# Two transformer-style blocks with attention, gated convolution and retention mixers

A Trainium2 kernel in raw Bass, and a series of changes to it. Each change is traced through the code, then its result is given.

The kernel keeps activations feature-major in SBUF (`X`, `H`) and uses one large tensor `A` as an arena whose column ranges are assigned by hand and reused from phase to phase. Python loops append closures to one queue per engine; `E.op` and `E.dma` return a semaphore name and count, and later operations receive these tokens as their waits. Weight blocks stream through a four-slot `ring` from the SP queue, and each slot is reloaded only after the last matmul that read it. Matmuls fill eight PSUM banks taken in turn, and `release` records which reads must finish before a bank's next first matmul. Attention units are generators that `pipeline` interleaves, and `E.fence` separates phases that reuse arena columns.

## The inputs

The reference program's inputs, by name, type and shape:

~~~text
x: float32 [1, 256, 1024]
mem: float32 [1, 256, 1024]
norm_mix: float32 [2, 1024]
w_in: float32 [2, 1024, 8004]
rel_bias_a: float32 [2, 8, 320]
lambda_vecs: float32 [2, 4, 64]
subln_b: float32 [2, 128]
w_up_a: float32 [2, 512, 1024]
w_up_b: float32 [2, 512, 1024]
w_up_c: float32 [2, 512, 1024]
w_out: float32 [2, 1024, 1024]
norm_cross: float32 [2, 1024]
w_q_x: float32 [2, 1024, 256]
w_kv_x: float32 [2, 1024, 512]
w_o_x: float32 [2, 256, 1024]
norm_ffn: float32 [2, 1024]
w_gu: float32 [2, 1024, 5632]
w_down: float32 [2, 2816, 1024]
mem_norm: float32 [1024]
final_norm: float32 [1024]
c_2: float32 [1, 1024]
ctx_2: float32 [1, 256, 1024]
c_ctx_2: float32 [1024]
w_mod_2: float32 [2, 1024, 9216]
b_mod_2: float32 [2, 9216]
norm_gain_2: float32 [2, 3, 1024]
ffn_a_in_2: float32 [2, 1024, 5632]
ffn_a_out_2: float32 [2, 2816, 1024]
ffn_b_in_2: float32 [2, 1024, 5632]
ffn_b_out_2: float32 [2, 2816, 1024]
even_in_2: float32 [1, 1024, 3072]
even_out_2: float32 [1, 1024, 1024]
na_q_gain_2: float32 [1, 64]
na_k_gain_2: float32 [1, 64]
na_rpb_2: float32 [1, 8, 15, 31]
hy_conv_w_2: float32 [1, 3, 1536]
hy_conv_b_2: float32 [1, 1536]
hy_fw1_2: float32 [1, 17, 64]
hy_fb1_2: float32 [1, 64]
hy_fw2_2: float32 [1, 64, 64]
hy_fb2_2: float32 [1, 64]
hy_fw3_2: float32 [1, 64, 64]
hy_fb3_2: float32 [1, 64]
hy_fw4_2: float32 [1, 64, 1024]
hy_freq_2: float32 [1, 64]
hy_bias_2: float32 [1, 512]
ret_in_2: float32 [1, 1024, 6144]
ret_out_2: float32 [1, 2048, 1024]
ret_logit_f_2: float32 [1, 4]
ret_logit_b_2: float32 [1, 4]
~~~

## The kernel

This version passes the check below. Parts that the changes do not touch are left out, as marked.

~~~python
import math
from contextlib import ExitStack
import numpy as np
import concourse.bass as bass
from concourse import mybir
F32 = mybir.dt.float32
ALU = mybir.AluOpType
ACT = mybir.ActivationFunctionType
AX_X = mybir.AxisListType.X
P = 128
NT = 256
EPS = 1e-6
NEG = -1e30
RING = 4
ARENA = 25600
OFF_Q = {"a": 0, "b": 1536, "c": 3072}
OFF_QI, OFF_KI, OFF_WI, OFF_G = 4608, 4864, 4928, 4932
def column_layout():
    at, n = {}, 0
    for name, width in (
        ("norm_mix", 16), ("norm_cross", 16), ("norm_ffn", 16), ("mem_norm", 8), ("final_norm", 8),
        ("subln", 2), ("c", 16), ("b_mod", 144), ("norm_gain", 48), ("q_gain", 1), ("k_gain", 1),
# ... lines 23 to 28 left out
COLS, NCOLS = column_layout()
def constants():
    f32 = np.float32
    out = {}
    eye = np.eye(128, dtype=f32)
    rot32 = np.zeros((128, 128), f32)
    rot64 = np.zeros((128, 128), f32)
    for m in range(128):
        b, d = m // 64 * 64, m % 64
        rot32[b + (d + 32) % 64, m] = -1.0 if d < 32 else 1.0
        rot64[(m + 64) % 128, m] = -1.0 if m < 64 else 1.0
    heads = np.zeros((128, 128), f32)
    heads[:64, :64] = 1.0 / 64
    heads[64:, 64:] = 1.0 / 64
    out["base"] = np.concatenate([eye, rot32, rot64, heads], axis=1)
    pos = np.arange(NT, dtype=f32)
    inv = (f32(10000.0) ** (-np.arange(0, 64, 2, dtype=f32) / f32(64))).astype(f32)
    ang = (pos[:, None] * inv[None, :]).astype(f32).astype(np.float64)
    pick = np.arange(128) % 32
    out["rope"] = np.concatenate([np.cos(ang).T[pick], np.sin(ang).T[pick]], axis=1).astype(f32)
    inv = (f32(10000.0) ** (-np.arange(64, dtype=f32) / f32(64))).astype(f32)
    t = np.arange(NT)
    pick = np.arange(128) % 64
    parts = []
    for q in ((t // 64).astype(f32), (t % 64).astype(f32)):
        ang = (q[:, None] * inv[None, :]).astype(f32).astype(np.float64)
        parts += [np.cos(ang).T[pick], np.sin(ang).T[pick]]
    out["axial"] = np.concatenate(parts, axis=1).astype(f32)
    def tiled(a):
        return a.reshape(2, 128, -1).transpose(1, 0, 2).reshape(128, -1)
    w = 2.0 * math.pi * (np.arange(NT) + 0.5) / 512.0
    ph = np.arange(NT)[:, None] * w[None, :]
    out["dft"] = np.concatenate(
        [tiled(np.cos(ph)), tiled(np.sin(ph)), tiled(np.cos(ph.T) / 256), tiled(np.sin(ph.T) / 256)], axis=1).astype(f32)
    tl = np.linspace(0.0, 1.0, NT, dtype=f32)[:, None]
    wl = (f32(2.0 * math.pi) * np.arange(NT, dtype=f32)[:, None] / f32(NT)).astype(f32)
    bands = np.linspace(1e-4, 7, 8, dtype=f32)
    bw = (bands * wl).astype(f32).astype(np.float64)
    out["emb"] = np.concatenate([tl, np.cos(bw), -np.sin(bw)], axis=-1).T.astype(f32).copy()
    deltas = np.linspace(math.log(1e-2) / 1.5, math.log(1e-2) / 0.3, 512, dtype=f32)
    out["win"] = tiled(np.exp((-tl * np.abs(deltas)).astype(f32).astype(np.float64))).astype(f32)
    col = np.arange(NT) % 64
    start = np.clip(col - 8, 0, 48)
    inside = (col[None, :] >= start[:, None]) & (col[None, :] < start[:, None] + 16)
    out["namask"] = tiled(np.where(inside, 0.0, NEG).astype(f32))
    j, i = np.arange(NT)[:, None], np.arange(NT)[None, :]
    out["decay"] = np.concatenate([
        tiled(np.maximum(i - j, 0)), tiled(np.maximum(j - i, 0)), tiled(i >= j), tiled(j >= i),
        tiled(256 + i - j), tiled(256 - i + j)], axis=1).astype(f32)
    row = np.zeros((1, 192), f32)
    row[0, :64] = 1.0
    row[0, 128:] = NEG
    out["row"] = row
    return out
class Engines:
    def __init__(self, names, sems):
        self.sems = sems
        self.queue = {n: [] for n in names}
        self.count = {n: 0 for n in sems}
        self.seen = {n: {} for n in names}
# ... lines 89 to 101 left out
    def op(self, eng, fn, *after):
        self.wait(eng, *after)
        self.count[eng] += 1
        self.queue[eng].append(lambda e: fn(e).then_inc(self.sems[eng], 1))
        return (eng, self.count[eng])
    def quiet(self, eng, fn, *after):
        self.wait(eng, *after)
        self.queue[eng].append(fn)
    def dma(self, eng, sem, out, in_, *after):
        self.wait(eng, *after)
        self.count[sem] += 16
        self.queue[eng].append(lambda e: e.dma_start(out, in_).then_inc(self.sems[sem], 16))
        return (sem, self.count[sem])
    def fence(self, names=("pe", "dve", "act", "pool")):
        now = [(n, self.count[n]) for n in names if self.count[n]]
        for n in names:
            self.wait(n, *[t for t in now if t[0] != n or n != "pe"])
    def last(self):
        return [(n, self.count[n]) for n in ("pe", "dve", "act", "pool") if self.count[n]]
def build(nc, io, dbg=None):
    es = ExitStack()
    with es:
        def sb(name, n, parts=P):
            return es.enter_context(nc.sbuf_tensor(name, [parts, n], F32))
        X = sb("X", 8 * 512)
        H = sb("H", 8 * 512)
        ring = [sb(f"ring{i}", 8 * 512) for i in range(RING)]
        A = sb("A", ARENA)
# ... lines 130 to 135 left out
        banks = [es.enter_context(nc.psum_tensor(f"bank{i}", [P, 512], F32)) for i in range(8)]
        names = ["pe", "dve", "act", "pool", "sp"]
        sem_names = ["pe", "dve", "act", "pool"] + [f"w{i}" for i in range(RING)] + [f"d{i}" for i in range(40)]
        sems = {n: es.enter_context(nc.semaphore("s_" + n)) for n in sem_names}
        E = Engines(names, sems)
        next_dma = [0]
        def load(out, in_, *after, eng="act"):
            s = f"d{next_dma[0]}"
            next_dma[0] += 1
            return E.dma(eng, s, out, in_, *after)
        bank_free = [[] for _ in range(8)]
        bank_turn = {}
        def bank(group):
            k = bank_turn.get(group, 0)
            bank_turn[group] = k + 1
            return group[k % len(group)]
        def release(b, *toks):
            bank_free[b] = list(toks)
        ALL = tuple(range(8))
        n_block = [0]
        ring_free = [[] for _ in range(RING)]
        def weights(src, k0, nk, n0, n):
            i = n_block[0] % RING
            n_block[0] += 1
            dst = ring[i][:, 0:nk * n].rearrange("p (c n) -> p c n", c=nk)
            tok = E.dma("sp", f"w{i}", dst,
                        src[k0 * P:(k0 + nk) * P, n0:n0 + n].rearrange("(c p) n -> p c n", p=P), *ring_free[i])
            return i, dst, tok
        def mm(out, lhsT, rhs, start, stop, *after, mark=False):
            fn = lambda e: e.matmul(out, lhsT, rhs, start=start, stop=stop)
            if mark:
                return E.op("pe", fn, *after)
            E.quiet("pe", fn, *after)
        def k_groups(chunks):
            return [(k, min(8, chunks - k)) for k in range(0, chunks, 8)]
        def project_t(src, chunks, n0, ncols, rhs, T, evacuate, *after, group=ALL):
            for b0 in range(0, ncols, 512):
                n = min(512, ncols - b0)
                tiles = n // P
                bs = [bank(group) for _ in range(tiles)]
                for g, (k0, nk) in enumerate(k_groups(chunks)):
                    i, w, wt = weights(src, k0, nk, n0 + b0, n)
                    for m in range(tiles):
                        for c in range(nk):
                            first, last = k0 + c == 0, k0 + c == chunks - 1
                            t = mm(banks[bs[m]][:, 0:T], w[:, c, m * P:(m + 1) * P], rhs(k0 + c), first, last,
                                   wt, list(after), bank_free[bs[m]] if first else None, mark=c == nk - 1)
                        if k0 + nk == chunks:
                            evacuate(b0 // P + m, bs[m], t)
                    ring_free[i] = [t]
        def project_n(src, chunks, n0, ncols, lhs, toks, evacuate, *after, group=ALL):
            for b0 in range(0, ncols, 512):
                n = min(512, ncols - b0)
                i, w, wt = weights(src, 0, chunks, n0 + b0, n)
                for m in range(toks):
                    b = bank(group)
                    for c in range(chunks):
                        t = mm(banks[b][:, 0:n], lhs(c, m), w[:, c, :], c == 0, c == chunks - 1,
                               wt, list(after), bank_free[b] if c == 0 else None, mark=c == chunks - 1)
                    evacuate(b0 // 512, m, b, t)
                ring_free[i] = [t]
        def flip():
            flip.n = getattr(flip, "n", 0) + 1
            return flip.n % 2
        flip_n = [0]
        def copy(out, in_, *after, eng=None):
            if eng is None:
                flip_n[0] += 1
                eng = "act" if flip_n[0] % 2 else "dve"
            if eng == "act":
                return E.op("act", lambda e: e.activation(out, in_, ACT.Copy), *after)
            return E.op("dve", lambda e: e.tensor_copy(out, in_), *after)
        def stt(out, in0, scalar, in1, op0, op1, *after):
            return E.op("dve", lambda e: e.scalar_tensor_tensor(out=out, in0=in0, scalar=scalar, in1=in1, op0=op0, op1=op1), *after)
        def tt(out, in0, in1, op, *after, eng="dve"):
            return E.op(eng, lambda e: e.tensor_tensor(out, in0, in1, op), *after)
        def ts(out, in0, s1, s2, op0, op1, *after):
            if s2 is None:
                return E.op("dve", lambda e: e.tensor_scalar(out, in0, s1, None, op0), *after)
            return E.op("dve", lambda e: e.tensor_scalar(out, in0, s1, s2, op0, op1), *after)
        def act(out, in_, fn, *after, **kw):
            return E.op("act", lambda e: e.activation(out, in_, fn, **kw), *after)
        def memset(out, v, *after, eng="pool"):
            return E.op(eng, lambda e: e.memset(out, v), *after)
        def pipeline(units):
            live = []
            units = list(units)
            while units or live:
                if units:
                    live.append(units.pop(0))
                live = [u for u in live if next(u, StopIteration) is not StopIteration]
        def a3(off, a, b):
            return A[:, off:off + a * b].rearrange("p (a b) -> p a b", a=a)
        def cl(name, i=0, n=1):
            return cols[:, COLS[name] + i:COLS[name] + i + n]
        t_base = load(base[:, :], io["k_base"])
        t_cols = load(cols[:, :], io["p_cols"])
        t_row = load(row[:, :], io["k_row"])
        ident = base[:, 0:128]
        rot32 = base[:, 128:256]
# ... lines 236 to 241 left out
        xl = x3[:, :, 0:NT]
        t_x = load(xl, io["xT"])
        t_ctx = load(x3[:, :, NT:512], io["ctxT"])
        start = [t_base, t_cols, t_row, t_ones, t_eps, t_x, t_ctx]
        for n in ("pe", "dve", "act", "pool"):
            E.wait(n, *start)
        def rstd_of(psum, scale, out, *after):
            t = act(out, psum, ACT.Sqrt, *after, bias=epsc[:, 0:1], scale=scale)
            return E.op("dve", lambda e: e.reciprocal(out, out), t), t
        def rms(x, g, out, sq, rs, T, *after):
            b = bank(ALL)
            for c in range(8):
                t = act(sq[:, c, :], x[:, c, :], ACT.Square, *after)
                tm = mm(banks[b][:, 0:T], ones[:, :], sq[:, c, :], c == 0, c == 7, t, bank_free[b] if c == 0 else None, mark=True)
            tr, tf = rstd_of(banks[b][:, 0:T], 1.0 / 1024, rs, tm)
            release(b, tf)
            for c in range(8):
                if g is None:
                    t = tt(out[:, c, :], x[:, c, :], rs, ALU.mult, tr)
                else:
                    t = stt(out[:, c, :], x[:, c, :], g[:, c:c + 1], rs, ALU.mult, ALU.mult, tr)
            return t
        S_BANKS, T_BANKS, O_BANKS = (0, 1, 2), (3, 4), (5, 6, 7)
        n_unit = [0]
        class Buffers:
            def __init__(self, off, n, size):
                self.off, self.n, self.size = off, n, size
                self.free = [[] for _ in range(n)]
                self.k = 0
            def get(self):
                i = self.k % self.n
                self.k += 1
                return i, A[:, self.off + i * self.size:self.off + (i + 1) * self.size], self.free[i]
        def stat(n=1):
            if n_unit[0] + n > 512:
                n_unit[0] = 0
            k = n_unit[0]
            n_unit[0] += n
            return small[:, k:k + n]
        def scores(b, lhsT, rhs, off, nk, chunked, *after):
            s = banks[b][:, off:off + nk]
            first = off == 0
            t = mm(s, lhsT, rhs, True, not chunked, *after, bank_free[b] if first else None, mark=True)
            if chunked:
                t = mm(s[:, nk - 64:nk], row[:, 0:128], row[:, 128:192], False, True, t, mark=True)
            return t
        def transposed(pbuf, nk, ptb, t_p):
# ... lines 289 to 294 left out
        def attention_unit(q, k, nk, vs, dst, pb, ptb, chunked=False, add=None, after=()):
# ... lines 296 to 298 left out
            yield
            if add is not None:
                sa = banks[b][:, 0:add.shape[-1]]
                t = tt(sa, sa, add, ALU.add, t)
# ... lines 303 to 306 left out
            yield
            i, pbuf, pfree = pb.get()
            p = pbuf[:, 0:nk]
            t = act(p, s, ACT.Exp, t, pfree, bias=nm, scale=0.125, accum_out=rs)
            release(b, t)
            t2 = E.op("dve", lambda e: e.reciprocal(rr, rs), t)
            t = ts(p, p, rr, None, ALU.mult, None, t2)
            yield
            tb, pi, pt, ptfree, t = transposed(p, nk, ptb, t)
            pb.free[i] = [t]
            yield
            t = copy(pt[:, 0:nk], banks[tb][:, 0:nk], t, ptfree)
            release(tb, t)
            yield
            ob = bank(O_BANKS)
            p0 = dst.start_partition if hasattr(dst, "start_partition") and not callable(dst.start_partition) else dst.start_partition()
            o = banks[ob][p0:p0 + 64, 0:P]
            n = nk // P
            for kk in range(n):
                t = mm(o, vs[kk], pt[:, kk * P:(kk + 1) * P], kk == 0, kk == n - 1, t, bank_free[ob] if kk == 0 else None, mark=kk == n - 1)
            ptb.free[pi] = [t]
            yield
            release(ob, copy(dst, o, t))
        Q = {"a": (0, 1024, 2048), "b": (3072, 4096, 5120), "c": (6144, 7168, 8192)}
        QI, KI, WI = 9216, 9728, 9984
        SC, MASK = 10000, 10400
        BIAS = 10800
        OT = {"a": 13872, "b": 14896, "c": 15920}
        PB, PT = 16944, 18480
        ROPE = 20016
        RAW = 20528
        TMP = 21552
        SQ = 22600
        RS = 24700
        MEMN = 0
        rope = A[:, ROPE:ROPE + 512]
        def first_block():
            memn = h3[:, :, NT:512]
            t_mem = load(a3(TMP, 8, 128), io["memT"][:, :, 0:128])
            t_mem2 = load(a3(TMP + 1024, 8, 128), io["memT"][:, :, 128:256])
            for half, t in ((0, t_mem), (1, t_mem2)):
                src = a3(TMP + 1024 * half, 8, 128)
# ... lines 349 to 354 left out
            E.fence()
            copy(xl, h3[:, :, 0:NT], eng="dve")
            E.fence()
        def layer_one(l, memn):
# ... lines 359 to 365 left out
            def keep(off):
                def f(m, b, t):
                    t = copy(A[:, off + m * NT:off + (m + 1) * NT], banks[b][:, 0:NT], t)
                    release(b, t)
                    done.append(t)
                return f
            project_t(io["w_q_x"][l], 8, 0, 256, lambda c: h[:, c, :], NT, keep(qx), t_h)
            project_t(io["w_kv_x"][l], 8, 0, 256, lambda c: memn[:, c, :], NT, keep(kx))
            def keep_v(nb, m, b, t):
                t = copy(A[:, vx + m * 256:vx + (m + 1) * 256], banks[b][:, 0:256], t)
                release(b, t)
                done.append(t)
# ... lines 378 to 380 left out
            for hd in range(4):
                r, p0 = hd // 2, hd % 2 * 64
                for t in range(2):
                    units.append(attention_unit(
                        A[p0:p0 + 64, qx + r * NT + t * P:qx + r * NT + (t + 1) * P],
                        A[p0:p0 + 64, kx + r * NT:kx + (r + 1) * NT], 256,
                        [A[:, vx + m * 256 + hd * 64:vx + m * 256 + hd * 64 + 64] for m in range(2)],
                        A[p0:p0 + 64, ox + r * NT + t * P:ox + r * NT + (t + 1) * P], pb, ptb))
            pipeline(units)
            E.fence()
            def add_x(scale):
                def f(m, b, t):
                    release(b, stt(xl[:, m, :], banks[b][:, 0:NT], scale, xl[:, m, :], ALU.mult, ALU.add, t))
                return f
# ... lines 395 to 401 left out
        def swiglu_in(w, rhs, T, hid, tmp, *after):
            toks = []
            gfree = [[] for _ in range(8)]
            for b0 in range(0, 2816, 512):
                n = min(512, 2816 - b0)
                acts = {}
                def gate(m, b, t, b0=b0):
                    s = (b0 // P + m) % 8
                    th = A[:, tmp + s * T:tmp + (s + 1) * T]
                    t1 = act(th, banks[b][:, 0:T], ACT.Tanh, t, gfree[s], scale=0.5)
                    t2 = stt(th, th, 1.0, banks[b][:, 0:T], ALU.add, ALU.mult, t1)
                    release(b, t2)
                    acts[m] = (s, th, t2)
                def up(m, b, t, b0=b0):
                    s, th, t2 = acts[m]
                    t3 = tt(hid(b0 // P + m), banks[b][:, 0:T], th, ALU.mult, t, t2)
                    release(b, t3)
                    gfree[s] = [t3]
                    toks.append(t3)
                project_t(w, 8, b0, n, rhs, T, gate, *after)
                project_t(w, 8, 2816 + b0, n, rhs, T, up)
            return [toks[-1]]
        def mixing(l, h, w_in):
            t_rope = load(rope, io["k_rope"], E.last()) if l == 0 else load(rope, io["k_rope"], E.last())
            t_rel = load(A[:, BIAS:BIAS + 3072], io["rel"][l], E.last())
            t_h = rms(xl, cl("norm_mix", 8 * l, 8), h, a3(SQ - 2048, 8, NT), A[:, RS:RS + NT], NT)
            allb = A[:, BIAS:BIAS + 3072]
            ts(allb, allb, 8.0, None, ALU.mult, None, t_rel)
            rhs = lambda c: h[:, c, :]
            raw_free = [[] for _ in range(4)]
            tmp_free = [[] for _ in range(2)]
            n_rot = [0]
            ROT_BANKS = (6, 7)
            MM = (0, 1, 2, 3, 4, 5)
            def plain(off):
                def f(m, b, t):
                    release(b, copy(A[:, off + m * NT:off + (m + 1) * NT], banks[b][:, 0:NT], t))
                return f
            def rotary(off):
                def f(m, b, t):
                    i = n_rot[0] % 4
                    j = n_rot[0] % 2
                    n_rot[0] += 1
                    raw = A[:, RAW + i * NT:RAW + (i + 1) * NT]
                    dst = A[:, off + m * NT:off + (m + 1) * NT]
                    tmp = A[:, TMP + j * NT:TMP + (j + 1) * NT]
                    t = act(raw, banks[b][:, 0:NT], ACT.Copy, t, raw_free[i])
                    release(b, t)
                    rb_ = bank(ROT_BANKS)
                    tr = mm(banks[rb_][:, 0:NT], rot32, raw, True, True, t, bank_free[rb_], mark=True)
                    t1 = tt(dst, raw, rope[:, 0:NT], ALU.mult, t, t_rope, eng="pool")
                    t2 = tt(tmp, banks[rb_][:, 0:NT], rope[:, NT:2 * NT], ALU.mult, tr, t_rope, tmp_free[j])
                    release(rb_, t2)
                    t3 = tt(dst, dst, tmp, ALU.add, t1, t2)
                    raw_free[i] = [tr, t1]
                    tmp_free[j] = [t3]
                return f
            def values(off):
                def f(nb, m, b, t):
                    release(b, copy(A[:, off + m * 512:off + (m + 1) * 512], banks[b][:, :], t))
                return f
            lhs = lambda c, m: h[:, c, m * P:(m + 1) * P]
# ... lines 464 to 474 left out
            for m in range(2):
                b = bank(MM)
                for c in range(8):
                    t = mm(banks[b][:, 0:4], lhs(c, m), w[:, c, 320:324], c == 0, c == 7, bank_free[b] if c == 0 else None, mark=c == 7)
                release(b, copy(A[:, WI + m * 4:WI + m * 4 + 4], banks[b][:, 0:4], t, eng="dve"))
            ring_free[i] = [t]
            for br in "abc":
# ... lines 482 to 594 left out
            def all_units():
                yield from chunk_units()
                for hd in range(4):
                    for t in range(2):
                        yield diff_unit(hd, t)
                yield from sparse_units()
# ... lines 601 to 616 left out
            Y, TG = 4096, 6144
# ... lines 618 to 623 left out
                    def gate(m, b, t, br=br):
                        s = (br * 4 + m) % 8
                        g_ = A[:, TG + s * NT:TG + (s + 1) * NT]
                        t = act(g_, banks[b][:, 0:NT], ACT.Tanh, t, gfree[s], scale=0.5)
                        release(b, t)
                        th[m] = (s, g_, t)
# ... lines 630 to 644 left out
            def add_x(m, b, t):
                release(b, stt(xl[:, m, :], banks[b][:, 0:NT], 0.5, xl[:, m, :], ALU.mult, ALU.add, t))
# ... lines 647 to 652 left out
        BSQ, BRS = 11264, 15360 + 512
        def modulation(i):
# ... lines 655 to 660 left out
            MMB, TB = (0, 1, 2, 3), (4, 5, 6, 7)
# ... lines 662 to 691 left out
        def modulate(j, T):
            sq = a3(BSQ, 8, 512)[:, :, 0:T]
            rs = A[:, BRS:BRS + T]
            t = rms(x3[:, :, 0:T], None, h3[:, :, 0:T], sq, rs, T)
            for c in range(8):
                for s in range(T // NT):
                    v = h3[:, c, s * NT:(s + 1) * NT]
                    if (c + s) % 2:
                        t1 = ts(v, v, gs4[:, j, c, s:s + 1], modt[:, 3 * j * 8 + c, s:s + 1], ALU.mult, ALU.add, t)
                    else:
                        t2 = act(v, v, ACT.Identity, t, scale=gs4[:, j, c, s:s + 1], bias=modt[:, 3 * j * 8 + c, s:s + 1])
            return [t1, t2]
        def add_mod(k, T):
            def f(m, b, t):
                for s in range(T // NT):
                    v = x3[:, m, s * NT:(s + 1) * NT]
                    r = stt(v, banks[b][:, s * NT:(s + 1) * NT], modt[:, k * 8 + m, s:s + 1], v, ALU.mult, ALU.add, t)
                release(b, r)
            return f
# ... lines 711 to 716 left out
            E.fence()
        def even(i):
            t_h = modulate(1, 512)
            E.fence()
            w = io["even_in_2"][0]
            QA, KA, VA, X0, X1, VV, OTE, BI = 0, 2048, 4096, 6144, 8192, 10240, 12288, 14336
            WK = 18432
            bi = a3(BI, 16, 256)
            t_nm = load(A[:, WK:WK + 512], io["k_namask"], E.last())
            tb = load(A[:, BI:BI + 4096], io["rpb"], E.last())
            nm3 = a3(WK, 2, 256)
            sqb, rsb = Buffers(WK + 512, 2, 512), Buffers(WK + 1536, 2, 512)
            def normed(off, gain):
                def f(m, b, t):
                    dst = A[:, off + m * 512:off + (m + 1) * 512]
                    t1 = copy(dst, banks[b][:, :], t, eng="act")
                    i1, sq, f1 = sqb.get()
                    t2 = act(sq, banks[b][:, :], ACT.Square, t, f1)
                    release(b, t1, t2)
                    nb_ = bank((6, 7))
                    t3 = mm(banks[nb_][:, :], heads64, sq, True, True, t2, bank_free[nb_], mark=True)
                    sqb.free[i1] = [t3]
                    i2, rs, f2 = rsb.get()
                    t4 = act(rs, banks[nb_][:, :], ACT.Sqrt, t3, f2, bias=epsc[:, 0:1])
                    release(nb_, t4)
                    t5 = E.op("dve", lambda e: e.reciprocal(rs, rs), t4)
                    t6 = stt(dst, dst, gain, rs, ALU.mult, ALU.mult, t5, t1)
                    rsb.free[i2] = [t6]
                return f
            rhs = lambda c: h3[:, c, :]
            G = (0, 1, 2, 3, 4, 5)
            project_t(w, 8, 0, 512, rhs, 512, normed(QA, cl("q_gain")), t_h, group=G)
            project_t(w, 8, 512, 512, rhs, 512, normed(KA, cl("k_gain")), t_h, group=G)
            def values(nb, m, b, t):
                release(b, copy(A[:, VA + m * 512:VA + (m + 1) * 512], banks[b][:, :], t))
            project_n(w, 8, 1024, 512, lambda c, m: h3[:, c, m * P:(m + 1) * P], 4, values, group=G)
            def conv(off, k):
                def f(m, b, t):
                    ch = 4 * k + m
                    d = A[:, off + m * 512:off + (m + 1) * 512]
                    d3 = d.rearrange("p (s t) -> p s t", s=2)
                    u3 = banks[b][:, :].rearrange("p (s t) -> p s t", s=2)
                    t = act(d, banks[b][:, :], ACT.Identity, t, scale=cl("conv_w", 12 + ch), bias=cl("conv_b", ch))
                    t = stt(d3[:, :, 1:NT], u3[:, :, 0:NT - 1], cl("conv_w", ch), d3[:, :, 1:NT], ALU.mult, ALU.add, t)
                    t = stt(d3[:, :, 0:NT - 1], u3[:, :, 1:NT], cl("conv_w", 24 + ch), d3[:, :, 0:NT - 1], ALU.mult, ALU.add, t)
                    release(b, t)
                return f
# ... lines 764 to 772 left out
            for hd in range(8):
                r, p0 = hd // 2, hd % 2 * 64
                for t_ in range(4):
                    lat = t_ < 2
                    k0 = 0 if lat else 256
                    nk = 512 if lat else 256
                    units.append(attention_unit(
                        A[p0:p0 + 64, QA + r * 512 + t_ * P:QA + r * 512 + (t_ + 1) * P],
                        A[p0:p0 + 64, KA + r * 512 + k0:KA + r * 512 + 512], nk,
                        [A[:, VA + m * 512 + hd * 64:VA + m * 512 + hd * 64 + 64] for m in range(0 if lat else 2, 4)],
                        A[p0:p0 + 64, OTE + r * 512 + t_ * P:OTE + r * 512 + (t_ + 1) * P], pb, ptb,
                        add=bi[:, hd * 2 + t_, :] if lat else None))
            pipeline(units)
            E.fence()
            DFT, FIL, FW = 0, 2048, 4096
            t_dft = load(A[:, DFT:DFT + 2048], io["k_dft"], E.last())
            WIN = 14336
            t_win = load(A[:, WIN:WIN + 1024], io["k_win"], E.last())
            t_fw = [load(A[0:17, FW:FW + 256], io["k_emb"], E.last()),
                    load(A[0:17, FW + 256:FW + 320], io["hy_fw1_2"][0], E.last()),
                    load(A[0:64, FW + 320:FW + 384], io["hy_fw2_2"][0], E.last()),
                    load(A[0:64, FW + 384:FW + 448], io["hy_fw3_2"][0], E.last()),
                    load(A[0:64, FW + 448:FW + 448 + 1024], io["hy_fw4_2"][0], E.last())]
            z, x0 = A[:, X1:X1 + 2048], A[:, X0:X0 + 2048]
            t_z = tt(z, A[:, VV:VV + 2048], z, ALU.mult)
            ZT = VV
            for s_ in range(4):
                b = bank(ALL)
                for m in range(4):
                    o, i_ = banks[b][:, m * P:(m + 1) * P], A[:, X1 + m * 512 + s_ * P:X1 + m * 512 + (s_ + 1) * P]
                    t = E.op("pe", lambda e, o=o, i_=i_: e.transpose(o, i_, ident), t_z, bank_free[b] if m == 0 else None)
                release(b, copy(A[:, ZT + s_ * 512:ZT + (s_ + 1) * 512], banks[b][:, :], t, t_z))
            E.wait("pe", *t_fw)
            prev = A[0:17, FW:FW + 256]
            t = None
            TWO_PI = 2.0 * math.pi
            C1 = 6.28125
            C2 = float(np.float32(TWO_PI - C1))
            C2 = float(np.frombuffer(np.array([np.frombuffer(np.float32(C2).tobytes(), np.uint32)[0] & 0xFFFFF000], np.uint32).tobytes(), np.float32)[0])
            C3 = float(np.float32(TWO_PI - C1 - C2))
            MAGIC = 12582912.0
            HB = 17408
            for n in range(3):
                wgt = A[0:17, FW + 256:FW + 320] if n == 0 else A[0:64, FW + 256 + 64 * n:FW + 320 + 64 * n]
                b = bank(ALL)
                t = mm(banks[b][0:64, 0:256], wgt, prev, True, True, t, bank_free[b], mark=True)
                arg = A[0:64, HB:HB + 256]
                kq = A[0:64, HB + 256:HB + 512]
                hn = A[0:64, HB + 512 + 256 * (n % 2):HB + 768 + 256 * (n % 2)]
                fb = cols[0:64, COLS["fb"] + n:COLS["fb"] + n + 1]
                fr = cols[0:64, COLS["freq"]:COLS["freq"] + 1]
                t = ts(arg, banks[b][0:64, 0:256], fb, fr, ALU.add, ALU.mult, t)
                release(b, t)
                t = ts(kq, arg, 1.0 / TWO_PI, None, ALU.mult, None, t)
                t = ts(kq, kq, MAGIC, None, ALU.add, None, t)
                t = ts(kq, kq, MAGIC, None, ALU.subtract, None, t)
                for cst in (C1, C2, C3):
# ... lines 830 to 833 left out
            AD = FIL
            win = a3(WIN, 2, 512)
            fw4 = A[0:64, FW + 448:FW + 448 + 1024]
            tad = []
            for m in range(2):
                bf, bb = bank(ALL), bank(ALL)
                lt = prev[:, m * P:(m + 1) * P]
                t1 = mm(banks[bf][:, :], lt, fw4[:, 0:512], True, True, t, bank_free[bf], mark=True)
                t2 = mm(banks[bb][:, :], lt, fw4[:, 512:1024], True, True, bank_free[bb], mark=True)
                a_ = A[:, AD + m * 512:AD + (m + 1) * 512]
                d_ = A[:, AD + 1024 + m * 512:AD + 1024 + (m + 1) * 512]
                t3 = tt(a_, banks[bf][:, :], win[:, m, :], ALU.mult, t1, t_win)
                t4 = tt(WINB(m), banks[bb][:, :], win[:, m, :], ALU.mult, t2)
                release(bf, t3)
# ... lines 848 to 857 left out
            HS = 15360
            HC = lambda k, m: A[:, HS + (k * 2 + m) * 512:HS + (k * 2 + m + 1) * 512]
            def forward(src, kind, f, dst, *after):
                b = bank(ALL)
                for m in range(2):
                    t = mm(banks[b][:, :], dft(kind, m)[:, f * P:(f + 1) * P], src(m), m == 0, m == 1,
                           list(after), bank_free[b] if m == 0 else None, mark=m == 1)
                t = copy(dst, banks[b][:, :], t)
                release(b, t)
                return t
# ... lines 868 to 871 left out
            ZS, YS, TP = FIL, FW, 17408
            CAT = 19456
            for s_ in range(2):
# ... lines 875 to 877 left out
                for f in range(2):
# ... lines 879 to 881 left out
                    p1, p2 = A[:, TP + f * 1024:TP + f * 1024 + 512], A[:, TP + f * 1024 + 512:TP + f * 1024 + 1024]
                    t1 = tt(yy(0, f), zz(0, f), HC(0, f), ALU.mult, tc_, ts_)
                    t2 = tt(p1, zz(1, f), HC(1, f), ALU.mult, ts_, eng="pool")
                    t3 = tt(yy(1, f), zz(1, f), HC(0, f), ALU.mult)
                    t4 = tt(p2, zz(0, f), HC(1, f), ALU.mult, tc_, eng="pool")
                    tys.append(tt(yy(0, f), yy(0, f), p1, ALU.subtract, t1, t2))
                    tys.append(tt(yy(1, f), yy(1, f), p2, ALU.add, t3, t4))
                for m in range(4):
# ... lines 890 to 894 left out
                                   tys, bank_free[b] if n == 0 else None, mark=n == 3)
                            n += 1
                    sl = slice(m * 512 + s_ * NT, m * 512 + (s_ + 1) * NT)
                    zv = A[:, X1 + m * 512 + s_ * NT:X1 + m * 512 + (s_ + 1) * NT]
                    cv = A[:, CAT + m * 512 + s_ * NT:CAT + m * 512 + (s_ + 1) * NT]
                    xv = A[:, X0 + m * 512 + s_ * NT:X0 + m * 512 + (s_ + 1) * NT]
                    t = stt(cv, zv, cl("hy_bias", m), banks[b][:, 0:NT], ALU.mult, ALU.add, t)
                    release(b, t)
                    tt(cv, cv, xv, ALU.mult, t, eng="dve")
                E.fence()
            dump("cat", A[:, CAT:CAT + 2048])
            cat = lambda c: A[:, OTE + c * 512:OTE + (c + 1) * 512] if c < 4 else A[:, CAT + (c - 4) * 512:CAT + (c - 3) * 512]
            project_t(io["even_out_2"][0], 8, 0, 1024, cat, 512, add_mod(5, 512))
            E.fence()
        def WINB(m):
            return A[:, 7200 + 1024 + m * 512:7200 + 1024 + (m + 1) * 512] if False else H[:, m * 512:(m + 1) * 512]
        def odd(i):
            t_h = modulate(1, 512)
            E.fence()
            w = io["ret_in_2"][0]
            QR, KR, VR, SG = 0, 2048, 6144, 14336
            WK = 18432
            AX = WK
            t_ax = load(A[:, AX:AX + 1024], io["k_axial"], E.last())
            rawb = Buffers(AX + 1024, 4, 256)
            tmpb = Buffers(AX + 2048, 2, 256)
            def rotated(dst, m, raw, t):
                cs = A[:, AX + (m % 2) * 512:AX + (m % 2) * 512 + 256]
                sn = A[:, AX + (m % 2) * 512 + 256:AX + (m % 2) * 512 + 512]
                rb = bank((6, 7))
                tr = mm(banks[rb][:, 0:NT], rot64, raw, True, True, t, bank_free[rb], mark=True)
                t1 = tt(dst, raw, cs, ALU.mult, t, t_ax, eng="pool")
                j, tmp, fr = tmpb.get()
                t2 = tt(tmp, banks[rb][:, 0:NT], sn, ALU.mult, tr, t_ax, fr)
                release(rb, t2)
                t3 = tt(dst, dst, tmp, ALU.add, t1, t2)
                tmpb.free[j] = [t3]
                return [tr, t1]
            def queries(m, b, t):
                j, raw, fr = rawb.get()
                t = act(raw, banks[b][:, 0:NT], ACT.Copy, t, fr)
                release(b, t)
                rawb.free[j] = rotated(A[:, QR + m * NT:QR + (m + 1) * NT], m, raw, t)
            def keys(m, b, t):
                j, raw, fr = rawb.get()
                t1 = act(raw, banks[b][:, 0:NT], ACT.Copy, t, fr, scale=1.0 / 16)
                t2 = act(A[:, KR + m * 512 + NT:KR + (m + 1) * 512], banks[b][:, NT:512], ACT.Copy, t, scale=1.0 / 16)
                release(b, t2)
                rawb.free[j] = rotated(A[:, KR + m * 512:KR + m * 512 + NT], m, raw, t1)
            def values(nb, m, b, t):
                release(b, copy(A[:, VR + m * 2048 + nb * 512:VR + m * 2048 + (nb + 1) * 512], banks[b][:, :], t))
            G = (0, 1, 2, 3, 4, 5)
            project_t(w, 8, 0, 1024, lambda c: h3[:, c, 0:NT], NT, queries, t_h, group=G)
# ... lines 948 to 950 left out
            def gates(m, b, t):
                j, th, fr = gb.get()
                t1 = act(th, banks[b][:, 0:NT], ACT.Tanh, t, fr, scale=0.5)
                t2 = stt(A[:, SG + m * NT:SG + (m + 1) * NT], th, 1.0, banks[b][:, 0:NT], ALU.add, ALU.mult, t1)
                release(b, t2)
                gb.free[j] = [t2]
# ... lines 957 to 975 left out
            DC = lambda k: H[:, k * 512:(k + 1) * 512]
            t_dc = load(H[:, 0:3072], io["k_decay"], E.last())
            MT = WK
            e2 = H[:, 3072:3584]
            ATB = Buffers(WK + 2048, 6, 256)
            OB, YB = Buffers(WK + 3584, 2, 512), Buffers(WK + 4608, 2, 512)
            S_B, O_B, T_B = (0, 1, 2), (3, 4, 5), (6, 7)
# ... lines 983 to 985 left out
            for hd in range(4):
                M = A[:, MT + (hd % 2) * 1024:MT + (hd % 2) * 1024 + 1024]
# ... lines 988 to 1042 left out
            def add_half(m, b, t):
                v = x3[:, m, 0:NT]
                release(b, stt(v, banks[b][:, 0:NT], hm[:, m:m + 1], v, ALU.mult, ALU.add, t, t_hm))
# ... lines 1046 to 1059 left out
        def dump(name, region=None):
            region = X[:, :] if region is None else region
            if dbg is not None and name in dbg:
                E.fence()
                s = f"d{next_dma[0]}"
                next_dma[0] += 1
                t = E.dma("act", s, dbg[name][:, 0:region.shape[-1]], region, E.last())
                E.wait("act", t)
                E.op("act", lambda e: e.activation(epsc[:, 0:1], epsc[:, 0:1], ACT.Copy))
                E.fence()
        first_block()
        dump("first")
        second_block()
        s_out = E.dma("act", "d39", io["outT"], xl, E.last())
        E.wait("act", s_out)
        block = es.enter_context(nc.Block())
        for name, deco in (("sp", block.sync), ("act", block.scalar), ("pe", block.tensor), ("dve", block.vector), ("pool", block.gpsimd)):
            def run(e, name=name):
                for f in E.queue[name]:
                    f(e)
            deco(run)
WEIGHTS = ["w_in", "w_up_a", "w_up_b", "w_up_c", "w_out", "w_q_x", "w_kv_x", "w_o_x", "w_gu", "w_down",
           "w_mod_2", "ffn_a_in_2", "ffn_a_out_2", "ffn_b_in_2", "ffn_b_out_2", "even_in_2", "even_out_2",
           "hy_fw1_2", "hy_fw2_2", "hy_fw3_2", "hy_fw4_2", "ret_in_2", "ret_out_2"]
def lay_out(v):
    f = {n: np.asarray(a) for n, a in v.items()}
    arrays = {n: np.ascontiguousarray(f[n]) for n in WEIGHTS}
    def features(a):
        return np.ascontiguousarray(a.reshape(256, 8, 128).transpose(2, 1, 0))
    arrays["xT"], arrays["memT"], arrays["ctxT"] = features(f["x"]), features(f["mem"]), features(f["ctx_2"])
    def column(a):
        return a.reshape(-1, 128).T
    def both(a):
        return np.concatenate([a, a]).reshape(128, 1)
    def spread(a):
        return np.broadcast_to(a.reshape(1, -1), (128, a.size))
    pieces = {
        "norm_mix": column(f["norm_mix"]), "norm_cross": column(f["norm_cross"]), "norm_ffn": column(f["norm_ffn"]),
        "mem_norm": column(f["mem_norm"]), "final_norm": column(f["final_norm"]), "subln": column(f["subln_b"]),
        "c": np.stack([column(f["c_2"]), column(f["c_ctx_2"])], axis=2).reshape(128, 16),
        "b_mod": column(f["b_mod_2"]), "norm_gain": column(f["norm_gain_2"]),
        "q_gain": both(f["na_q_gain_2"][0]), "k_gain": both(f["na_k_gain_2"][0]),
        "conv_w": column(f["hy_conv_w_2"]), "conv_b": column(f["hy_conv_b_2"]), "hy_bias": column(f["hy_bias_2"]),
        "fb": np.concatenate([both(f[n][0]) for n in ("hy_fb1_2", "hy_fb2_2", "hy_fb3_2")], axis=1),
        "freq": both(f["hy_freq_2"][0]), "lam": spread(f["lambda_vecs"]),
        "logit": spread(np.concatenate([f["ret_logit_f_2"], f["ret_logit_b_2"]])),
    }
    arrays["p_cols"] = np.ascontiguousarray(np.concatenate([pieces[n] for n in COLS], axis=1))
    view = np.lib.stride_tricks.sliding_window_view
    rel = np.pad(np.flip(f["rel_bias_a"][:, :, 0:319], axis=2), ((0, 0), (0, 0), (0, 193)))
    rel = view(rel, 256, axis=2)
    rel = np.concatenate([np.flip(rel[:, :, 128:256, 0:128], axis=2), np.flip(rel[:, :, 0:128, :], axis=2)], axis=3)
    arrays["rel"] = np.ascontiguousarray(rel.transpose(0, 2, 1, 3)).reshape(2, 128, 3072)
    rpb = np.pad(f["na_rpb_2"][0], ((0, 0), (0, 0), (48, 49)))
    rpb = np.flip(view(rpb, 64, axis=2)[:, :, 0:64], axis=2)
    rpb = np.stack([rpb[:, 7 - r:11 - r] for r in range(4)]).reshape(2, 2, 8, 4, 64, 64)
    arrays["rpb"] = np.ascontiguousarray(rpb.transpose(1, 4, 2, 0, 3, 5)).reshape(128, 4096)
    for n, a in constants().items():
        arrays["k_" + n] = a
    return arrays
def kernel(**inputs):
    import concourse.bacc as bacc
    from concourse.bass_utils import run_bass_kernel_spmd
    nc = bacc.Bacc("TRN2", target_bir_lowering=False, num_devices=1)
    arrays = lay_out(inputs)
    io = {n: nc.dram_tensor(n, a.shape, F32, kind="ExternalInput").ap() for n, a in arrays.items()}
    io["outT"] = nc.dram_tensor("outT", [128, 8, 256], F32, kind="ExternalOutput").ap()
    build(nc, io)
    r = run_bass_kernel_spmd(nc, [arrays], core_ids=[0])
    got = r.results[0]["outT"]
    return np.ascontiguousarray(got.transpose(2, 1, 0)).reshape(1, 256, 1024)
~~~

## The check

Each version is built for the chip and then run in the instruction-level simulator with its race detector on. The run must end, and the outputs must be finite and agree with the reference within bounds. A version can fail by a data race (a PSUM bank conflict among them), a semaphore race, a deadlock, NaN or inf, wrong values, a read of memory that it has not written, or a refusal by the build. The simulator fills memory that was never written with NaN and refuses most reads of bytes that still belong to an earlier tile.

## Change 1, to the kernel above

~~~diff
--- before.py
+++ after.py
@@ -1105,13 +1105,11 @@
         "logit": spread(np.concatenate([f["ret_logit_f_2"], f["ret_logit_b_2"]])),
     }
     arrays["p_cols"] = np.ascontiguousarray(np.concatenate([pieces[n] for n in COLS], axis=1))
-    view = np.lib.stride_tricks.sliding_window_view
     rel = np.pad(np.flip(f["rel_bias_a"][:, :, 0:319], axis=2), ((0, 0), (0, 0), (0, 193)))
-    rel = view(rel, 256, axis=2)
-    rel = np.concatenate([np.flip(rel[:, :, 128:256, 0:128], axis=2), np.flip(rel[:, :, 0:128, :], axis=2)], axis=3)
-    arrays["rel"] = np.ascontiguousarray(rel.transpose(0, 2, 1, 3)).reshape(2, 128, 3072)
+    rel = np.stack([np.concatenate([rel[:, :, 255 - p:383 - p], rel[:, :, 127 - p:383 - p]], axis=2) for p in range(128)], axis=1)
+    arrays["rel"] = np.ascontiguousarray(rel).reshape(2, 128, 3072)
     rpb = np.pad(f["na_rpb_2"][0], ((0, 0), (0, 0), (48, 49)))
-    rpb = np.flip(view(rpb, 64, axis=2)[:, :, 0:64], axis=2)
+    rpb = np.stack([rpb[:, :, 63 - q:127 - q] for q in range(64)], axis=2)
     rpb = np.stack([rpb[:, 7 - r:11 - r] for r in range(4)]).reshape(2, 2, 8, 4, 64, 64)
     arrays["rpb"] = np.ascontiguousarray(rpb.transpose(1, 4, 2, 0, 3, 5)).reshape(128, 4096)
     for n, a in constants().items():
~~~

The host code in `lay_out` now builds `rel` and `rpb` by stacking explicit slices, in place of flipped `sliding_window_view` windows. Two things are to be checked: whether each slice start, such as `255 - p`, `127 - p` and `63 - q`, selects the elements of the flipped window it replaces, and whether the `np.stack` axes give the reshapes to 3072 and 4096 columns the same element order.

After the pad, `rel` is 319 + 193 = 512 long, and window s of width 256 holds elements s to s + 255. Flipping windows 128 to 255 puts window 255 - p in row p, cut to 128 elements, which is `255 - p:383 - p`. Flipping windows 0 to 127 puts window 127 - p there with all 256, which is `127 - p:383 - p`. For `rpb`, flipping 64 windows of width 64 gives `63 - q:127 - q`. Starts go down to 0 and ends up to 383 and 127, the same elements the windows covered, so no slice is cut short.

The old concatenation had shape (2, 8, 128, 384), and `transpose(0, 2, 1, 3)` made it (2, 128, 8, 384). Each new piece is (2, 8, 384), and `np.stack` with `axis=1` over 128 values of p gives that same shape, with 8 × 384 = 3072. For `rpb`, `axis=2` puts q where the flipped window axis stood, and the reshape and transpose after it are unchanged. `view` has no other use in `lay_out`, so both uploaded arrays are identical.

Verdict: it passes the check.

Result: the version passed the check.

## Change 2, to the kernel above

This one passes the check and is taken as given; some later changes start from it.

~~~diff
--- before.py
+++ after.py
@@ -194,9 +194,6 @@
                                wt, list(after), bank_free[b] if c == 0 else None, mark=c == chunks - 1)
                     evacuate(b0 // 512, m, b, t)
                 ring_free[i] = [t]
-        def flip():
-            flip.n = getattr(flip, "n", 0) + 1
-            return flip.n % 2
         flip_n = [0]
         def copy(out, in_, *after, eng=None):
             if eng is None:
@@ -319,7 +316,7 @@
             release(tb, t)
             yield
             ob = bank(O_BANKS)
-            p0 = dst.start_partition if hasattr(dst, "start_partition") and not callable(dst.start_partition) else dst.start_partition()
+            p0 = dst.base_partition()
             o = banks[ob][p0:p0 + 64, 0:P]
             n = nk // P
             for kk in range(n):
@@ -422,7 +419,7 @@
                 project_t(w, 8, 2816 + b0, n, rhs, T, up)
             return [toks[-1]]
         def mixing(l, h, w_in):
-            t_rope = load(rope, io["k_rope"], E.last()) if l == 0 else load(rope, io["k_rope"], E.last())
+            t_rope = load(rope, io["k_rope"], E.last())
             t_rel = load(A[:, BIAS:BIAS + 3072], io["rel"][l], E.last())
             t_h = rms(xl, cl("norm_mix", 8 * l, 8), h, a3(SQ - 2048, 8, NT), A[:, RS:RS + NT], NT)
             allb = A[:, BIAS:BIAS + 3072]
@@ -907,7 +904,7 @@
             project_t(io["even_out_2"][0], 8, 0, 1024, cat, 512, add_mod(5, 512))
             E.fence()
         def WINB(m):
-            return A[:, 7200 + 1024 + m * 512:7200 + 1024 + (m + 1) * 512] if False else H[:, m * 512:(m + 1) * 512]
+            return H[:, m * 512:(m + 1) * 512]
         def odd(i):
             t_h = modulate(1, 512)
             E.fence()
~~~

## Change 3, on top of change 2

~~~diff
--- before.py
+++ after.py
@@ -808,7 +808,7 @@
             C2 = float(np.frombuffer(np.array([np.frombuffer(np.float32(C2).tobytes(), np.uint32)[0] & 0xFFFFF000], np.uint32).tobytes(), np.float32)[0])
             C3 = float(np.float32(TWO_PI - C1 - C2))
             MAGIC = 12582912.0
-            HB = 17408
+            HB = 1536 + FW
             for n in range(3):
                 wgt = A[0:17, FW + 256:FW + 320] if n == 0 else A[0:64, FW + 256 + 64 * n:FW + 320 + 64 * n]
                 b = bank(ALL)
@@ -1102,13 +1102,11 @@
         "logit": spread(np.concatenate([f["ret_logit_f_2"], f["ret_logit_b_2"]])),
     }
     arrays["p_cols"] = np.ascontiguousarray(np.concatenate([pieces[n] for n in COLS], axis=1))
-    view = np.lib.stride_tricks.sliding_window_view
     rel = np.pad(np.flip(f["rel_bias_a"][:, :, 0:319], axis=2), ((0, 0), (0, 0), (0, 193)))
-    rel = view(rel, 256, axis=2)
-    rel = np.concatenate([np.flip(rel[:, :, 128:256, 0:128], axis=2), np.flip(rel[:, :, 0:128, :], axis=2)], axis=3)
-    arrays["rel"] = np.ascontiguousarray(rel.transpose(0, 2, 1, 3)).reshape(2, 128, 3072)
+    rel = np.stack([np.concatenate([rel[:, :, 255 - p:383 - p], rel[:, :, 127 - p:383 - p]], axis=2) for p in range(128)], axis=1)
+    arrays["rel"] = np.ascontiguousarray(rel).reshape(2, 128, 3072)
     rpb = np.pad(f["na_rpb_2"][0], ((0, 0), (0, 0), (48, 49)))
-    rpb = np.flip(view(rpb, 64, axis=2)[:, :, 0:64], axis=2)
+    rpb = np.stack([rpb[:, :, 63 - q:127 - q] for q in range(64)], axis=2)
     rpb = np.stack([rpb[:, 7 - r:11 - r] for r in range(4)]).reshape(2, 2, 8, 4, 64, 64)
     arrays["rpb"] = np.ascontiguousarray(rpb.transpose(1, 4, 2, 0, 3, 5)).reshape(128, 4096)
     for n, a in constants().items():
~~~

The change moves the filter network's scratch base `HB` from 17408 to `1536 + FW`, and builds `rel` and `rpb` from stacked slices. Two things are to be checked: whether `arg`, `kq` and both `hn` slots at the new `HB` avoid all columns of `A` still to be read, the `FW` weights and `X0` included, and whether the stacked slices reproduce the old `rel` and `rpb` element for element.

`FW` is 4096, so `HB` becomes 5632. The last filter weights end at `FW + 448 + 1024`, column 5568, so `arg` at 5632 to 5887 and `kq` at 5888 to 6143 are clear of them. `hn` starts at `HB + 512 + 256 * (n % 2)`: 6144 for n = 0 and 2, and 6400 for n = 1, on partitions 0 to 63. `X0` is 6144, with 2048 columns. The two `hn` slots are therefore exactly the first 512 columns of `X0`, the block for m = 0.

That block is still to be read. After the filter network, `tt(cv, cv, xv, ALU.mult, t, eng="dve")` multiplies by `xv`, which for m = 0 is columns 6144 to 6399 at `s_` = 0 and 6400 to 6655 at `s_` = 1. Its `t` descends from the filter products, so the `hn` writes have landed.

The host slices do hold: row p takes windows 255 - p and 127 - p, row q takes window 63 - q, and the stack axes keep the old order. But 64 gate channels are now filter activations, and `project_t` over `cat` spreads them into every output feature.

Verdict: it gives wrong values.

Result: the version gave wrong values.

~~~text
output 0 (1, 256, 1024): relative error 7.308e-02 (under 2e-2 is asked for); farthest at (0, 94, 397): -1.8994241952896118 for -0.31689608097076416
~~~

## Change 4, on top of change 2

This one passes the check and is taken as given; later changes start from it.

~~~diff
--- before.py
+++ after.py
@@ -1102,13 +1102,11 @@
         "logit": spread(np.concatenate([f["ret_logit_f_2"], f["ret_logit_b_2"]])),
     }
     arrays["p_cols"] = np.ascontiguousarray(np.concatenate([pieces[n] for n in COLS], axis=1))
-    view = np.lib.stride_tricks.sliding_window_view
     rel = np.pad(np.flip(f["rel_bias_a"][:, :, 0:319], axis=2), ((0, 0), (0, 0), (0, 193)))
-    rel = view(rel, 256, axis=2)
-    rel = np.concatenate([np.flip(rel[:, :, 128:256, 0:128], axis=2), np.flip(rel[:, :, 0:128, :], axis=2)], axis=3)
-    arrays["rel"] = np.ascontiguousarray(rel.transpose(0, 2, 1, 3)).reshape(2, 128, 3072)
+    rel = np.stack([np.concatenate([rel[:, :, 255 - p:383 - p], rel[:, :, 127 - p:383 - p]], axis=2) for p in range(128)], axis=1)
+    arrays["rel"] = np.ascontiguousarray(rel).reshape(2, 128, 3072)
     rpb = np.pad(f["na_rpb_2"][0], ((0, 0), (0, 0), (48, 49)))
-    rpb = np.flip(view(rpb, 64, axis=2)[:, :, 0:64], axis=2)
+    rpb = np.stack([rpb[:, :, 63 - q:127 - q] for q in range(64)], axis=2)
     rpb = np.stack([rpb[:, 7 - r:11 - r] for r in range(4)]).reshape(2, 2, 8, 4, 64, 64)
     arrays["rpb"] = np.ascontiguousarray(rpb.transpose(1, 4, 2, 0, 3, 5)).reshape(128, 4096)
     for n, a in constants().items():
~~~

## Change 5, on top of change 4

~~~diff
--- before.py
+++ after.py
@@ -726,7 +726,7 @@
             def normed(off, gain):
                 def f(m, b, t):
                     dst = A[:, off + m * 512:off + (m + 1) * 512]
-                    t1 = copy(dst, banks[b][:, :], t, eng="act")
+                    t1 = copy(dst, banks[b][:, :], t, eng="dve")
                     i1, sq, f1 = sqb.get()
                     t2 = act(sq, banks[b][:, :], ACT.Square, t, f1)
                     release(b, t1, t2)
~~~

In `normed`, the copy of `banks[b]` into `dst` moves from the Scalar engine to the Vector engine, while the `ACT.Square` read stays on the Scalar engine. Two things are to be checked: whether the two engines' reads of `banks[b]` are ordered or may safely overlap, and whether `t1` and `t2` hold back the bank's next matmul and `t1` the in-place `stt` on `dst`.

`t` is the token of the last matmul into `banks[b]`. The copy, now on the Vector queue, waits for `t` alone. `act(sq, banks[b][:, :], ACT.Square, t, f1)` waits for `t` and `f1`. `sqb` has two slots whose `free` lists start empty, so for the first two tiles `f1` adds nothing; afterwards it holds `t3`, the matmul that read the slot two tiles before. Neither wait names this tile's `t1`, and the copy does not wait for `t2`. Once the matmul signals, Vector and Scalar may both read all 512 columns of one bank on partitions 0 to 127, with nothing ordering them.

The Trainium skill's PSUM page states that two engines on one bank and quadrant at once collide, two reads included, and that the hardware does not arbitrate. On the Scalar engine alone, a strict FIFO, the pair could not meet.

`release(b, t1, t2)` does hold the bank's next first matmul for both reads, and `t6` names `t1` before the in-place `stt`. Those lines order later users only; the two reads race on the bank.

Verdict: it fails with a data race.

Result: the version failed with a data race.

~~~text
PsumBankConflict: PSUM bank conflict (core 0): Activation READ(bank4) and the earlier DVE READ(bank4) both use PSUM bank 4, partitions 0-31, and nothing orders them: the earlier instruction is DVE instruction #1244 and engine Activation is only synchronized with DVE instructions through #1243. Two engines may not access one 2048-byte PSUM bank within the same 32-partition quadrant at the same time, reads included and whether or not their bytes overlap (here partitions 0-127 on DVE and 0-127 on Activation): the bank is one single-ported RAM per partition and the hardware does not arbitrate. On trn2 the NEFF runs to completion and NRT reports TRAINIUM_NC_ERROR_TYPE_PSUM_COLLISION (NRT_EXEC_COMPLETED_WITH_ERR, code 1004), a colliding read can return corrupted data and a colliding Activation or DVE write is mostly dropped; measured for every pairing of a PE write, an Activation read or write and a DVE read or write in one block, clean across quadrants and across banks. Order the two with a semaphore wait, or put them on different banks. (neuron-cc's scheduler fences such pairs, in a pass concourse does not run; Tile serializes the accesses to each PSUM bank.)
[cut]
~~~
